# Bidirectional chunked mLSTM block with MLP and gated per-token embedding, float32

A Trainium2 kernel in Tile, and a series of changes to it. Each change is traced through the code, then its result is given.

Sixteen chunks of 128 tokens pass through input projections, a forward and a backward mLSTM recurrence, an output projection, an MLP and a gated embedding layer. Large matrix products run on the tensor engine with operands split into a high and a low F32R part, some of them in the seven-product form listed in `SEVEN`. Most intermediates live in rotating SBUF tags: `H` with `NH` slots, `O` with 7, `S` with 6; projections and backward states go through DRAM tensors such as `kq_d`, `og_d` and `cb_d`. The order of emission is set by lists of step names (`TR`, `ORDER_1`, `ORDER`, `ORDER_X`, `TAIL`) and by `weave`, `run` and `run7`. Tile adds the semaphores between engines and DMAs and gives each tile a slot at its first write.

## The inputs

The reference program's inputs, by name, type and shape:

~~~text
x: float32 [1, 2048, 1024]
p: float32 [1, 1, 2048, 256]
norm_mix: float32 [1, 1024]
norm_mlp: float32 [1, 1024]
norm_ple: float32 [1, 1024]
norm_final: float32 [1024]
mlstm_w_in: float32 [1, 1024, 3088]
mlstm_b_gates: float32 [1, 4, 4]
mlstm_head_norm: float32 [1, 1024]
mlstm_w_out: float32 [1, 1024, 1024]
pool_w_in: float32 [0, 1024, 1024]
pool_w_grp: float32 [0, 4, 256, 256]
pool_scale: float32 [0, 1024]
pool_w_out: float32 [0, 1024, 1024]
mlp_w1: float32 [1, 1024, 4096]
mlp_w2: float32 [1, 4096, 1024]
ple_w: float32 [1, 256, 1024]
ple_gate_w: float32 [1, 1024, 1024]
ple_gate_b: float32 [1, 1024]
~~~

## The kernel

This version passes the check below. Parts that the changes do not touch are left out, as marked.

~~~python
from contextlib import ExitStack
import concourse.bass as bass
import concourse.tile as tile
from concourse import mybir
from concourse.masks import make_identity
from concourse._compat import with_exitstack
F32 = mybir.dt.float32
F32R = mybir.dt.float32r
AF = mybir.ActivationFunctionType
ALU = mybir.AluOpType
AX = mybir.AxisListType
PSUM = bass.MemoryType.PSUM
DRAM = bass.MemoryType.DRAM
P = 128
S = 2048
D = 1024
KD = D // P
NC = S // P
H = 4
DK = 128
DV = 256
DVE = DV + 1
DVX = DV + 2
DFF = 4096
PLE = 256
EPS = 1e-6
NH = 39
NO = 7
QC, KC, VC, OC, GC = 0, 512, 1024, 2048, 3072
@with_exitstack
def hybrid_mlstm_kernel(
    ctx: ExitStack,
    tc: tile.TileContext,
    x: bass.AP,
    p: bass.AP,
    norm_mix: bass.AP,
    norm_mlp: bass.AP,
    norm_ple: bass.AP,
    norm_final: bass.AP,
# ... lines 40 to 49 left out
):
# ... lines 51 to 53 left out
    const = ctx.enter_context(tc.tile_pool(name="const", bufs=1))
    dram = ctx.enter_context(tc.tile_pool(name="dram", bufs=1, space=DRAM))
    psm = ctx.enter_context(tc.tile_pool(name="psm", bufs=1, space=PSUM))
    sb = ctx.enter_context(tc.tile_pool(name="sb", bufs=1))
    def ps_mm(name):
        return psm.tile([P, 512], F32, tag="mm", bufs=4, name=name)
    def ps_tr(name):
        return psm.tile([P, 512], F32, tag="tr", bufs=3, name=name)
    def ps_s(name):
        return psm.tile([P, 512], F32, tag="s", bufs=1, name=name)
    def Ht(name, shape, dt=F32):
        return sb.tile(shape, dt, tag="H", bufs=NH, name=name)
    def Ot(name, shape, dt=F32):
        return sb.tile(shape, dt, tag="O", bufs=NO, name=name)
    def St(name, shape, dt=F32):
        return sb.tile(shape, dt, tag="S", bufs=6, name=name)
    class Engine:
        def __init__(self, engine):
            self.engine, self.last, self.strict = engine, None, False
        def __getattr__(self, name):
            f = getattr(self.engine, name)
# ... lines 75 to 86 left out
    V, A, G, TE, SP = Engine(nc.vector), Engine(nc.scalar), nc.gpsimd, Engine(nc.tensor), nc.sync
# ... lines 88 to 95 left out
    def act(o_, i_, func, **kw):
        name = "sigmoid" if func == AF.Sigmoid else "exp_ln"
        if name == "exp_ln" and table["set"] != name:
            in_order(lambda: A.preload_act_table_set("natural_log_exp_and_others"))
        table["set"] = name
        in_order(lambda: A.activation(o_, i_, func, **kw))
    in_order(lambda: A.preload_act_table_set("natural_log_exp_and_others"))
    table["set"] = "exp_ln"
    ident = const.tile([P, P], F32, name="ident")
    make_identity(nc, ident)
    ones = const.tile([P, P], F32, name="ones")
    G.memset(ones, 1.0)
    gains = {nm: const.tile([P, KD], F32, name=f"g_{nm}") for nm in ("mix", "hn", "ple")}
    def gain_load(nm, g):
        SP.dma_start(gains[nm], g.rearrange("(k p) -> p k", p=P))
    kq_d = dram.tile([NC, P, 2, H, P], F32, name="kq_d")
    kt_d = dram.tile([NC * P, 4, P], F32, name="kt_d")
    g_d = dram.tile([NC, 16, P], F32, name="g_d")
    v_d = dram.tile([NC, P, D], F32, name="v_d")
    og_d = dram.tile([NC, P, KD, P], F32, name="og_d")
    cb_d = dram.tile([NC, P, 2, H, DVX], F32, name="cb_d")
    h1_d = dram.tile([NC, P, D], F32, name="h1_d")
    nm_d = dram.tile([NC, 2, H, P], F32, name="nm_d")
    in_d = dram.tile([NC, 2, H, P], F32, name="in_d")
    dc_d = dram.tile([P], F32, name="dc_d")
    def weave(main, side):
        n, done = len(main), 0
        for i, f in enumerate(main):
            upto = -(-(i + 1) * len(side) // n)
            for g in side[done:upto]:
                g()
            done = upto
            f()
    def split(hi, lo, src, eng=None):
        A.copy(hi, src)
        (eng or V).tensor_tensor(lo, src, hi.bitcast(F32), op=ALU.subtract)
    def rstd(ss, n, out=None):
        T = lambda nm: sb.tile([P, 8], F32, tag=nm, bufs=3, name=nm)[:, :n]
# ... lines 134 to 143 left out
    def small(nm, bufs=3):
        return sb.tile([P, 8], F32, tag=nm, bufs=bufs, name=nm)
# ... lines 146 to 149 left out
    class Weight:
        def __init__(self, src, shape):
            self.srcs = src if isinstance(src, list) else [src]
            self.shape = shape
        def dma(self, tile_=None):
            self.st = (tile_ or Ht)("wst", self.shape)
            at = 0
            for src in self.srcs:
                n = src.shape[-1]
                SP.dma_start(self.st[..., at:at + n], src)
                at += n
        def prep(self, eng=None, gain=None):
            self.hi = Ht("whi", self.shape, F32R)
            self.lo = Ht("wlo", self.shape, F32R)
            if gain is None:
                split(self.hi, self.lo, self.st, eng)
            else:
                A.activation(self.hi, self.st, AF.Copy, scale=gain)
                V.scalar_tensor_tensor(self.lo, self.st, gain, self.hi.bitcast(F32), op0=ALU.mult, op1=ALU.subtract)
            self.st = None
    def cols_w(w, c0, n=P):
        return Weight(w[:, c0:c0 + n].rearrange("(k p) n -> p k n", p=P), [P, KD, n])
    def rows_w(w, r0):
        return Weight(w[r0:r0 + P, :], [P, D])
    class Job:
        def __init__(self, groups, weights=(), side=()):
            self.groups, self.weights, self.side = groups, list(weights), list(side)
            self.ready = False
            self.at = [[] for _ in self.groups]
    def run(jobs):
        def dma(i):
            if i < len(jobs):
                for w in jobs[i].weights:
                    w.dma()
        for i, j in enumerate(jobs):
            if i == 0 and j.ready:
                dma(1)
            elif i == 0:
                dma(0)
                for w in j.weights:
                    w.prep()
                dma(1)
            dma(i + 2)
            nxt = [w.prep for w in jobs[i + 1].weights] if i + 1 < len(jobs) else []
            if any(j.at):
                for i, g in enumerate(j.groups):
                    for f in j.at[i] + (nxt if i == 0 else []) + [g]:
                        f()
            else:
                weave(j.groups, nxt + j.side)
    class Prep:
        order = staticmethod(lambda z: z.rearrange("p (j t) -> p j t", j=4))
        rows = staticmethod(lambda d, t: d[t])
        def __init__(self, load, gain, raws=None):
            self.load, self.gain = load, gain
            self.raw = raws
            self.hi, self.lo, self.pair = [None] * KD, [None] * KD, []
        def dma(self):
            if self.raw is None:
                self.raw = []
                for j in range(4):
                    t = Ot("raw", [P, D])
                    SP.dma_start(t, self.load(j))
                    self.raw.append(t)
# ... lines 214 to 223 left out
        def scale(self):
            r = rstd(self.ss[:, :4], 4)
            for j in range(4):
                V.tensor_scalar_mul(self.xs[j], self.raw[j], r[:, j:j + 1])
        def tr(self, k):
            pt = ps_tr("pt")
            for j in range(4):
# ... lines 231 to 236 left out
        def dma1(self, j):
            self.raw = self.raw or []
            t = Ot("raw", [P, D])
            SP.dma_start(t, self.load(j))
            self.raw.append(t)
# ... lines 242 to 274 left out
    def shuffle(dst, m, srcs, tile_=Ht):
# ... lines 276 to 278 left out
        for q in range(4):
            G.dma_start(dst[8 * m:8 * m + 8, :, q].rearrange("b i e -> i b e"),
                        y[32 * q:32 * q + 32].rearrange("i b j t -> i b (j t)"))
    def shuffled(src, m, tile_=Ht):
        z = tile_("z", [P, 2, 512])
        SP.dma_start(z, src[8 * m:8 * m + 8].rearrange("(k b) i q e -> (b i) k (q e)", b=4))
        return z
    def by_tile(z):
        return z.rearrange("p (q j t) -> p j q t", q=4, j=4)
# ... lines 288 to 290 left out
    class Early(Prep):
        order = staticmethod(by_tile)
        rows = staticmethod(lambda d, t: by_quad(d, t))
        def __init__(self, load, gain, name):
            super().__init__(load, gain)
            self.d = dram.tile([32, 32, 4, P], F32, name=name)
            self.z = [None] * 4
# ... lines 298 to 309 left out
        def get(self, m):
            self.z[m] = shuffled(self.d, m, Ot)
        def tr(self, k):
            t = Ht("xT", [P, 2, 512], F32R)
            g = self.gain[:, k:k + 1]
# ... lines 315 to 324 left out
    gcol = const.tile([P, P], F32, name="gcol")
    wcol = const.tile([P, P], F32, name="wcol")
    ecol = const.tile([P, P], F32, name="ecol")
    dcb = const.tile([P, P], F32, name="dcb")
    NF = DFF // P
    NQ = S // 256
    SEVEN = [("A11", "B11", 0), ("A12", "B21", 2), ("S2", "T2", 0), ("S1", "T1", 1), ("S3", "T3", 0),
             ("S4", "B22", 1), ("A22", "T4", 0)]
    sub_, add_ = ALU.subtract, ALU.add
    def products(A_, B_, n, after):
        ps = [None] * 3
        def product(i, an, bn, bk):
            def f():
                first = ps[bk] is None
                if first:
                    ps[bk] = (ps_mm, ps_mm, ps_tr)[bk]("p" + "abc"[bk])
                for k in range(n):
                    ah, al = A_.get(an, k)
                    bh, bl = B_.get(bn, k)
                    mm3(ps[bk], ah, al, bh, bl, first and k == 0, k == n - 1, skip_group_check=not first)
                after(i, ps[bk])
            return f
        return [product(i, *s) for i, s in enumerate(SEVEN)]
    def hi_lo(shape):
        n = 1
# ... lines 350 to 355 left out
    class Left:
        single = False
        def __init__(self, n):
            self.n, self.ops = n, {}
        def preps(self, eng, eng2=None):
            n, eng2 = self.n, eng2 or eng
            def alloc():
                if n > 2:
                    self.s = [Ht("sa", [P, 2, n, P]) for _ in range(2)]
                else:
                    t = Ht("sa", [P, 4, n, P])
                    self.s = [t[:, 0:2], t[:, 2:4]]
            def s12():
                alloc()
                (r1, r2), s = self.r, self.s[0]
                eng.tensor_tensor(s[:, 0], r1[:, :, P:], r2[:, :, P:], op=add_)
                eng.tensor_tensor(s[:, 1], s[:, 0], r1[:, :, :P], op=sub_)
            def s34():
                (r1, r2), s = self.r, self.s
                eng2.tensor_tensor(s[1][:, 0], r1[:, :, :P], r1[:, :, P:], op=sub_)
                eng2.tensor_tensor(s[1][:, 1], r2[:, :, :P], s[0][:, 1], op=sub_)
            def op(names, src, cut):
                def f():
                    t = src()
                    hl = hi_lo(t.shape)
                    split(hl[0], hl[1], t)
                    for i, nm in enumerate(names):
                        self.ops[nm] = lambda k, i=i: tuple(cut(x, i, k) for x in hl)
                return f
            by_col = lambda x, i, k: x[:, k, i * P:(i + 1) * P]
            by_row = lambda x, i, k: x[:, i, k]
            one = lambda x, i, k: x[:, k]
            if n > 2 and self.single:
                raw = lambda j, i: lambda: self.r[j][:, :, i * P:(i + 1) * P]
                src = {"A11": raw(0, 0), "A12": raw(1, 0), "A22": raw(1, 1), "S1": lambda: self.s[0][:, 0],
                       "S2": lambda: self.s[0][:, 1], "S3": lambda: self.s[1][:, 0], "S4": lambda: self.s[1][:, 1]}
                ops = [[op([an], src[an], one)] for an, _, _ in SEVEN]
                ops[0].insert(0, s12)
                ops[2].insert(0, s34)
                return ops
            return [s12, op(["A11"], lambda: self.r[0][:, :, :P], by_col),
                    op(["A12", "A22"], lambda: self.r[1], by_col), s34,
                    op(["S1", "S2"], lambda: self.s[0], by_row),
                    op(["S3", "S4"], lambda: self.s[1], by_row)]
        def get(self, nm, k):
            return self.ops[nm](k)
    class LeftW(Left):
        single = True
        def __init__(self, w, c0):
            super().__init__(4)
            self.w, self.c0 = w, c0
        def dma(self):
            self.r = []
            for j in range(2):
                t = Ot("wst", [P, 4, 256])
                SP.dma_start(t, self.w[j * 512:j * 512 + 512, self.c0:self.c0 + 256].rearrange("(k p) n -> p k n", p=P))
                self.r.append(t)
    class Right1:
        def __init__(self):
            self.z, self.ops = {}, {}
        def split(self, nm):
            for m in range(2):
                hl = hi_lo([P, 2, 512])
                split(hl[0], hl[1], self.z[nm, m])
                self.ops[nm, m] = hl
        def get(self, nm, k):
            hi, lo = self.ops[nm, k // 2]
            return hi[:, k % 2], lo[:, k % 2]
    class Job7:
        def __init__(self, left, B_, n, after, prep=None):
            self.left, self.groups = left, products(left, B_, n, after)
            self.prep = left.preps(V) if prep is None else prep
            self.side, self.post = [], [[] for _ in self.groups]
    LEAD = 3
    def run7(jobs, deep=None):
        def dma(i):
            if i < len(jobs):
                jobs[i].left.dma()
        def both(fs):
            def f():
                for h in fs:
                    h()
            return f
        for i, j in enumerate(jobs):
            nx = jobs[i + 1] if i + 1 < len(jobs) else None
            if i == 0:
                dma(1)
            ahead = [t for t in (i + 2, i + 3) if (t == i + 2 and (deep is None or t <= deep)) or
                     (t == i + 3 and deep is not None and t > deep)]
            main = [[g] + p_ for g, p_ in zip(j.groups, j.post)]
            if j.left.single:
                for at, fs in enumerate(j.prep[LEAD:]):
                    main[at][:0] = fs
            nxt = []
            if nx and nx.left.single:
                for at, fs in enumerate(nx.prep[:LEAD]):
                    main[7 - LEAD + at][:0] = fs
            elif nx:
                nxt = nx.prep
            for t in ahead:
                if t < len(jobs):
                    if jobs[t].left.single:
                        main[7 - LEAD].append(jobs[t].left.dma)
                    else:
                        dma(t)
            weave([both(fs) for fs in main], nxt + j.side)
    gt = {}
    def feat_group(w, pr, evac, c0, bank=ps_mm):
        def f():
            ps = bank("psf")
            for k in range(KD):
                mm3(ps, w.hi[:, k], w.lo[:, k], pr.hi[k], pr.lo[k], k == 0, k == KD - 1)
            evac(pr.order(ps), c0)
        return f
    def as_(like, t):
        return t.rearrange("p c (q t) -> p c q t", q=4) if len(like.shape) == 4 else t
    kty = {}
    def store(c, dst, src):
        (SP if c >= 8 else G).dma_start(dst, src)
    def k_shuffle(t, h, c0):
        for m in range(2):
# ... lines 477 to 486 left out
        def f(ps, c0):
            t = St("ev", [P, 4, P])
            tv = as_(ps, t)
            if qk == 0:
                A.activation(tv, ps, AF.Copy, scale=DK ** -0.5)
            else:
                V.tensor_copy(tv, ps)
            store(c0, kq_d[c0:c0 + 4, :, qk, h, :].rearrange("c p t -> p c t"), t)
            if qk == 0:
                k_shuffle(t, h, c0)
        return f
    def o_evac(j):
        def f(ps, c0):
            t = St("ev", [P, 4, P])
            act(as_(ps, t), ps, AF.Sigmoid)
            V.tensor_scalar_mul(t, t, gains["hn"][:, j:j + 1])
            store(c0, og_d[c0:c0 + 4, :, j, :].rearrange("c p t -> p c t"), t)
        return f
    def slab_job(prs, blk, col, evac, banks=(ps_mm, ps_mm)):
        w = cols_w(w_in, col)
        return Job([feat_group(w, prs[s], evac, blk * 8 + s * 4, banks[s]) for s in range(2)], [w])
    def v_groups(prs, blk, c0, n, ws, nk):
        gate = c0 + n == D
        def group(tt):
            first = blk == 1 and c0 == 0 and tt == 0
            pr, sl = prs[tt // 4], slice((tt % 4) * P, (tt % 4 + 1) * P)
            ps1 = []
            def high():
                ps = ps_mm("psv")[:, :n]
                ps1.append(ps)
                for k in range(KD):
                    for xk in (pr.hi, pr.lo):
                        TE.matmul(ps, xk[k][:, sl], ws[k // nk].hi[:, k % nk], start=k == 0 and xk is pr.hi, stop=False)
            def f():
                ps = ps1[0] if first else ps_mm("psv")[:, :n + 16 * gate]
                if first:
                    for k in range(KD):
                        TE.matmul(ps, pr.hi[k][:, sl], ws[k // nk].lo[:, k % nk], start=False, stop=k == KD - 1)
                else:
                    for k in range(KD):
                        w = ws[k // nk]
                        mm3(ps, pr.hi[k][:, sl], pr.lo[k][:, sl], w.hi[:, k % nk], w.lo[:, k % nk],
                            k == 0, k == KD - 1)
                t = St("ev", [P, 512])[:, :n]
                (A.copy if tt % 2 else V.tensor_copy)(t, ps[:, :n])
                store(blk * 8, pr.rows(v_d, blk * 8 + tt)[..., c0:c0 + n], t)
                if gate:
                    if tt == 0:
                        gt[blk] = sb.tile([P, 8, 16], F32, tag="gt", name="gt")
                    V.tensor_copy(gt[blk][:, tt], ps[:, n:])
# ... lines 537 to 547 left out
    def gate_rows(blk):
        pt = ps_tr("ptg")[:, :P]
        TE.transpose(pt, gt[blk].rearrange("p c g -> p (c g)"), ident)
        t = sb.tile([P, P], F32, tag="gr", name="gr")
# ... lines 552 to 561 left out
    def gate_bias():
        sm = gate_rc["sm"] = sb.tile([P, 16], F32, tag="gsm", name="sm")
# ... lines 564 to 568 left out
    def gate_prep():
# ... lines 570 to 578 left out
        I, F = z(4), z(5)
# ... lines 580 to 600 left out
        rec = sb.tile([64, 3, NC + 1], F32, tag="rec", name="rec")
# ... lines 602 to 644 left out
    def cols(t, d, c):
        return t.rearrange("p (d h c) -> p d h c", d=2, h=H)[:, d, :, c]
    def kt_load(c, tile_=St):
        t = tile_("kt", [P, 4, H, 32])
        SP.dma_start(t, kt_d[c * P:(c + 1) * P].rearrange("p a (h j) -> p a h j", h=H))
        return t
# ... lines 651 to 659 left out
    def v_load(c):
        t = Ht("vst", [P, D])
        SP.dma_start(t, v_d[c])
        return t.rearrange("p (h v) -> p h v", h=H)
    def v_split(t, eng=None, m=G):
        r = [Ht("vh", [P, H, DVX], F32R), Ht("vl", [P, H, DVX], F32R)]
        for hl in range(2):
            m.memset(r[hl][:, :, DV:DVX].bitcast(F32), 0.0)
        m.memset(r[0][:, :, DV:DV + 1].bitcast(F32), 1.0)
        split(r[0][:, :, 0:DV], r[1][:, :, 0:DV], t, eng)
        return r
# ... lines 671 to 682 left out
    def bwd_steps(c):
        s = {}
        def load():
            s["kt"] = kt_load(c, Ot)
            s["v"] = v_load(c)
        def one():
            s["vx"] = v_split(s["v"], m=V)
            s["wk"] = wk_of(s["kt"], 1, c)
# ... lines 691 to 697 left out
    ta_d = dram.tile([4, 2, P, 2, 512], F32, name="ta_d")
    class TokensA(Right1):
        def __init__(self, prs):
            super().__init__()
            self.prs = prs
# ... lines 703 to 711 left out
            def store(nm):
                G.dma_start(ta_d[int(nm[1]) - 1, m], s[nm])
# ... lines 714 to 723 left out
                def f():
                    new(nm)
                    for i in range(2):
                        t = s[nm][:, i]
                        if a[0] == "T":
                            for n_, x_ in enumerate(self.parts(b, 2 * m + i)):
                                V.tensor_tensor(t, s[a][:, i] if n_ == 0 else t, x_.bitcast(F32), op=sub_)
                        else:
                            h_, l_ = self.parts(a, 2 * m + i)
                            V.tensor_tensor(t, h_.bitcast(F32), s[b][:, i], op=sub_)
                            V.tensor_tensor(t, t, l_.bitcast(F32), op=add_)
                    store(nm)
# ... lines 736 to 741 left out
    def pair_job(B_, blk, col, finish, scale=None):
        e = {}
        def after(i, ps):
            t = St("ev", [P, 512])
            if i in (0, 2, 3, 6):
                if scale is None:
                    A.copy(t, ps)
                else:
                    A.activation(t, ps, AF.Copy, scale=scale)
                if i < 6:
                    e[i] = t
                else:
                    finish(t, 1, 0)
            else:
                t = e.pop({1: 0, 4: 3, 5: 2}[i])
                if scale is None:
                    V.tensor_tensor(t, ps, t, op=add_)
                else:
                    V.scalar_tensor_tensor(t, ps, scale, t, op0=ALU.mult, op1=add_)
                finish(t, *{1: (0, 0), 4: (1, 1), 5: (0, 1)}[i])
        left = LeftW(w_in, col)
        return Job7(left, B_, 4, after)
    def kq_pair(B_, blk, qk, hp):
        yy = {}
        def finish(t, i, l):
            h, c0 = 2 * hp + i, blk * 8 + 4 * l
            t = t.rearrange("p (c t) -> p c t", c=4)
            SP.dma_start(kq_d[c0:c0 + 4, :, qk, h, :].rearrange("c p t -> p c t"), t)
            if qk:
                return
            if l not in yy:
                yy[l] = [Ht("y", [P, 2, 8, 2, 32]), 0]
            y = yy[l][0]
            for m in range(2):
                V.transpose(y[:, m, :, i, :], t[:, 2 * m:2 * m + 2].rearrange("p c (b i) -> p (c b) i", i=32))
            yy[l][1] += 1
            if yy[l][1] == 2:
                for m in range(2):
                    for a in range(4):
                        G.dma_start(kt_d[(c0 + 2 * m) * P:(c0 + 2 * m + 2) * P, a, 64 * hp:64 * hp + 64].rearrange("(b i) e -> i b e", i=32),
                                    y[32 * a:32 * a + 32, m].rearrange("i b h j -> i b (h j)"))
        return pair_job(B_, blk, (QC if qk else KC) + hp * 256, finish, None if qk else DK ** -0.5)
    def o_pair(B_, blk, jp):
        def finish(t, i, l):
            j, c0 = 2 * jp + i, blk * 8 + 4 * l
            act(t, t, AF.Sigmoid)
            V.tensor_scalar_mul(t, t, gains["hn"][:, j:j + 1])
            SP.dma_start(og_d[c0:c0 + 4, :, j, :].rearrange("c p t -> p c t"), t.rearrange("p (c t) -> p c t", c=4))
        return pair_job(B_, blk, OC + jp * 256, finish)
    wo = [rows_w(w_out, k * P) for k in range(KD)]
    class Chunk:
        Cf = Cs = None
        ss, nss = None, H
        def __init__(self, c):
            self.c = c
        def dma(self):
            c = self.c
            self.kq = Ht("kq", [P, 2, H, P])
            SP.dma_start(self.kq, kq_d[c])
            self.mb = Ht("mb", [P, 2, H, P])
            SP.dma_start(self.mb, nm_d[c].partition_broadcast(P))
            self.ib = Ht("ib", [P, 2, H, P])
            SP.dma_start(self.ib, in_d[c].partition_broadcast(P))
        def dma1(self):
            c = self.c
            self.v = v_load(c)
            self.kt = kt_load(c)
            self.cb = None
            if c < NC - 1:
                self.cb = [Ht(nm, [P, H, DVX], F32R) for nm in ("Chi", "Clo")]
                for i in range(2):
                    G.dma_start(self.cb[i], cb_d[c, :, i].bitcast(F32R))
        def split_v(self):
            self.vx = v_split(self.v, V)
        def dma2(self):
            c = self.c
            self.og = Ot("og", [P, KD, P])
            SP.dma_start(self.og, og_d[c])
            self.xt = Ot("xt", [P, D])
            SP.dma_start(self.xt, x[c * P:(c + 1) * P, :])
        def scores(self):
            self.pS = ps_s("pS")
            for h in range(H):
                TE.matmul(self.pS[:, h * P:(h + 1) * P], self.kq[:, 0, h], self.kq[:, 1, h], start=True, stop=True)
        def pre(self):
            for d in range(2):
                G.tensor_tensor(self.ib[:, d], self.kq[:, 1], self.ib[:, d], op=ALU.mult)
        def exps(self):
            for d in range(2):
                for h in range(H):
                    i = d * 64 + h * NC + self.c
                    act(self.mb[:, d, h], self.mb[:, d, h], AF.Exp, bias=gcol[:, i:i + 1])
                sgn = 1 if d == 0 else -1
                G.affine_select(out=self.mb[:, d], in_=self.mb[:, d], pattern=[[0, H], [sgn, P]],
                                compare_op=ALU.is_ge, fill=0.0, base=0, channel_multiplier=-sgn)
        def weights(self):
            self.pT = [Ht("pTh", [P, 2, H, P], F32R), Ht("pTl", [P, 2, H, P], F32R)]
            for d in range(2):
                V.tensor_tensor(self.mb[:, d], self.pS.rearrange("p (h t) -> p h t", h=H), self.mb[:, d], op=ALU.mult)
                A.copy(self.pT[0][:, d], self.mb[:, d])
            for d in range(2):
                V.tensor_tensor(self.pT[1][:, d], self.mb[:, d], self.pT[0][:, d].bitcast(F32), op=ALU.subtract)
            self.nt = [None, None]
        def q_split(self):
            self.qs = [Ht("qsh", [P, 2, H, P], F32R), Ht("qsl", [P, 2, H, P], F32R)]
            split(self.qs[0], self.qs[1], self.ib, G)
        def wk_split(self):
            if self.c < NC - 1:
                self.wk = wk_of(self.kt, 0, self.c)
        def nums(self, d):
            C = Chunk.Cs if d == 0 else self.cb
            self.nt[d] = Ht("nt", [P, H, DVE])
            for h in range(H):
                pn = ps_mm("pn")[:, :DVX]
                mm3(pn, self.pT[0][:, d, h], self.pT[1][:, d, h], self.vx[0][:, h], self.vx[1][:, h], True, C is None)
                if C is not None:
                    mm3(pn, self.qs[0][:, d, h], self.qs[1][:, d, h], C[0][:, h], C[1][:, h], False, True)
                A.copy(self.nt[d][:, h], pn[:, :DVE])
        def state(self):
# ... lines 861 to 909 left out
    hid_d = dram.tile([NQ, P, 2, NF // 2, 256], F32, name="hid_d")
    x0_d = dram.tile([2, KD, P, 512], F32, name="x0_d")
    tz_d = dram.tile([4, 2, P, 2, 512], F32, name="tz_d")
    class Left1(LeftW):
        def __init__(self, f):
            super().__init__(w1, f * 256)
    class Left2(Left):
        def __init__(self, q, p0, n):
            super().__init__(n)
            self.q, self.p0 = q, p0
        def dma(self):
            n, p0 = self.n, self.p0
            if n > 2:
                self.r = []
                for c in range(2):
                    t = Ht("hst", [P, n, 256])
                    SP.dma_start(t, hid_d[self.q, :, c, p0:p0 + n])
                    self.r.append(t)
            else:
                t = Ht("hst", [P, 2, n, 256])
                self.r = [t[:, 0], t[:, 1]]
                SP.dma_start(t, hid_d[self.q, :, :, p0:p0 + n])
    class Right2:
        def __init__(self, p):
            self.p, self.ops = p, {}
        def dma(self):
            self.r = []
            for j in range(2):
                t = Ht("wst", [P, 2, 512])
                SP.dma_start(t, w2[(2 * self.p + j) * P:(2 * self.p + j + 1) * P, :].rearrange("p (l n) -> p l n", l=2))
                self.r.append(t)
        def preps(self):
# ... lines 942 to 946 left out
            def t34():
# ... lines 948 to 950 left out
                V.tensor_tensor(t[1][:, 1], r2[:, 0], t[0][:, 1], op=sub_)
            def op(names, src):
                def f():
                    t = src()
                    hl = hi_lo(t.shape)
                    split(hl[0], hl[1], t)
                    for i, nm in enumerate(names):
                        self.ops[nm] = tuple(x[:, i] if len(names) > 1 else x for x in hl)
                return f
# ... lines 960 to 962 left out
        def __init__(self, pairs):
            self.pairs = pairs
        def get(self, nm, k):
            return self.pairs[k].ops[nm]
    class Tokens0(Right1):
        rows = staticmethod(lambda d, t: d[t])
        def steps(self, t):
# ... lines 970 to 976 left out
            def norm(chunk):
                s["xs"] = Ht("xs", [P, D])
                V.scalar_tensor_tensor(s["xs"], s["raw"], chunk.rh[:, H:H + 1], rowc["mlp"], op0=ALU.mult, op1=ALU.mult)
            def tr():
                z = Ot("zt", [P, KD, P])
                for g4 in range(2):
# ... lines 983 to 990 left out
        def zload(self, nm):
            j, l = int(nm[1]) - 1, int(nm[2]) - 1
            for m in range(2):
# ... lines 994 to 996 left out
                self.z[nm, m] = t
        def sums(self, nm):
            z = self.z
            for m in range(2):
# ... lines 1001 to 1018 left out
    class Tokens1(Right1):
        rows = staticmethod(by_quad)
        def __init__(self):
            super().__init__()
            self.e = [Early_row(lambda j, s=s: h1_d[8 + s * 4 + j], None, f"mlp{s}_d") for s in range(2)]
        def at(self, nm, m, tile_=Ht):
            return shuffled(self.e[int(nm[2]) - 1].d, 2 * (int(nm[1]) - 1) + m, tile_)
        def sums(self, m):
            s = {}
            def load():
# ... lines 1029 to 1094 left out
    class Early_p:
        def __init__(self, t0):
            self.t0 = t0
            self.d = dram.tile([8, 32, 4, P], F32, name=f"p{t0}_d")
        def dma(self):
            self.raw = Ht("praw", [P, 4, PLE])
            if self.t0 >= NC // 2:
                SP.dma_start(self.raw, p[self.t0 * P:(self.t0 + 4) * P, :].rearrange("(j t) n -> t j n", t=P))
            else:
                for j in range(4):
                    SP.dma_start(self.raw[:, j], by_quad(p.rearrange("(c t) n -> c t n", t=P), self.t0 + j))
# ... lines 1106 to 1113 left out
    class Early_h:
        def __init__(self, t0):
            self.d = dram.tile([32, 32, 4, 64], F32, name=f"h2{t0}_d")
# ... lines 1117 to 1129 left out
    class Tok:
        def __init__(self, t, pt, e):
            self.t, self.pt, self.e = t, pt, e
# ... lines 1133 to 1135 left out
        def norm(self):
            ss, self.r = small("ss1"), small("rt", 4)[:, 0:1]
            A.activation(Ht("jn", [P, D]), self.h2, AF.Square, scale=1.0 / 32.0, accum_out=ss[:, 0:1])
            rstd(ss[:, :1], 1, self.r)
        def tr(self, i):
            if i == 0:
                self.hi, self.lo = Ht("xTh", [P, KD, P], F32R), Ht("xTl", [P, KD, P], F32R)
# ... lines 1143 to 1185 left out
    def x_tile(t):
        return x[t * P:(t + 1) * P, :]
    pa = {1: [Prep(lambda j, s=s: x_tile(8 + s * 4 + j), gains["mix"]) for s in range(2)],
          0: [Early(lambda j, s=s: x_tile(s * 4 + j), gains["mix"], f"mix{s}_d") for s in range(2)]}
    jobs = {}
    seq = []
    for b in (1, 0):
        jobs[b, "v"] = v_jobs(pa[b], b)
        if b == 1:
            continue
        jobs[b, "k"] = [slab_job(pa[b], b, KC + h * P, kq_evac(0, h)) for h in range(H)]
        jobs[b, "q"] = [slab_job(pa[b], b, QC + h * P, kq_evac(1, h), (ps_mm, (ps_tr, ps_mm)[b])) for h in range(H)]
        jobs[b, "o"] = [slab_job(pa[b], b, OC + j * P, o_evac(j)) for j in range(KD)]
    o, q = jobs[0, "o"], jobs[0, "q"]
    qa = Job([j.groups[0] for j in q], [w for j in q for w in j.weights])
    qb = Job([j.groups[1] for j in q])
    fin = Job([], o[6].weights + o[7].weights)
    xa = TokensA(pa[1])
    kp, qp, op_ = [[f(xa, 1, *x_) for x_ in xs_] for f, xs_ in (
        (kq_pair, [(0, 0), (0, 1)]), (kq_pair, [(1, 0), (1, 1)]), (o_pair, [(0,), (1,), (2,), (3,)]))]
    pairs1 = kp + qp + op_
    seq = [jobs[0, "v"][1], jobs[0, "v"][0]] + jobs[0, "k"] + o[:6] + [qa, fin]
    strict(V, A, TE)
    v0 = jobs[1, "v"][0]
    v0.ready = True
    p0 = pa[1][0]
    p0.dma1(0)
    row1 = const.tile([1, D], F32, name="row1")
    SP.dma_start(row1, norm_mix[0].unsqueeze(0))
    halves = [slice(n * 512, (n + 1) * 512) for n in range(2)]
    rowc["mix"] = []
    for sl in halves:
        pb_ = ps_mm("prow")
        TE.matmul(pb_, ones[0:1], row1[:, sl], start=True, stop=True)
        rowc["mix"].append((pb_, sl))
    v0.weights[0].dma()
    p0.dma1(1)
    for w in v0.weights[1:]:
        w.dma()
    p0.dma1(2)
# ... lines 1226 to 1230 left out
    rowc["mix"] = [(row, slice(0, D))]
    v0.weights[0].prep()
    p0.tr1(0)
    v0.weights[1].prep()
    v0.weights[2].prep()
    p0.norm1(1)
    v0.weights[3].prep()
    v0g = list(v0.groups)
    v0g[0]()
# ... lines 1240 to 1247 left out
    gain_load("mix", norm_mix[0])
    gain_load("hn", head_norm[0])
    p0.tr1(2)
    p0.norm1(3)
# ... lines 1252 to 1279 left out
    for i, fs in enumerate(([w0[0].prep, w0[1].prep] + t0[:2], t0[2:6], t0[6:] + [w0[2].prep, lambda: w0[3].dma(Ot)], t1[:2] + [lambda: w0[4].dma(Ot)],
                            t1[2:], [w0[3].prep], [w0[4].prep])):
        f2.post[i] += fs
    u1, u0 = jobs[0, "v"]
    u0.groups = [lambda: weave(u0g[:4], pa[0][1].trs())] + (u0g := list(u0.groups))[4:9] + [
        lambda: gate_rows(0)] + u0g[9:10] + [gate_prep] + u0g[10:]
    bw = []
    for c in range(NC - 1, 0, -1):
        bw.append(bwd_steps(c))
    steps = [bw[0][0]]
    for i, s in enumerate(bw):
        nl = bw[i + 1][0] if i + 1 < len(bw) else (lambda: None)
        steps += [lambda s=s, nl=nl: (nl(), s[1]()), s[2]]
    o = jobs[0, "o"]
    u1g = list(u1.groups)
    u1.groups = [u1g[0], steps[0], u1g[1], lambda: gate_col("w", wcol), u1g[2], steps[1], u1g[3],
                 lambda: weave(u1g[4:], [steps[2], lambda: (gate_col("g", gcol), gate_col("em", ecol))] + steps[3:8])]
    slots = [j.at[i] for j in jobs[0, "k"][:3] + o[:6] + [qa] for i in range(2)]
    for i in (4, 10, 16):
        slots[i:i] = [slots[i]]
    for at, f in zip(slots, steps[8:]):
        at.append(f)
    assert len(slots) == len(steps) - 8
    ch = [Chunk(c) for c in range(NC)]
    ORDER = "n0 d1 s e T S p1 q n1 d2 k w sl m v d o0 o1 me".split()
    def step(c, nm):
        nx = ch[c + 1] if c + 1 < NC else None
        n2 = ch[c + 2] if c + 2 < NC else None
        f = {"d2": ch[c].dma2, "n0": lambda: ch[c].nums(0), "n1": lambda: ch[c].nums(1), "s": ch[c].state,
             "sl": ch[c].state_lo, "m": ch[c].norm, "me": ch[c].norm_end}
        if c > 0:
            f |= {"o0": lambda: ch[c - 1].out(0), "o1": lambda: ch[c - 1].out(1), "T": ch[c - 1].transposes}
        if nx:
            f |= {"d1": nx.dma1, "S": nx.scores, "k": nx.wk_split, "e": nx.exps, "w": nx.weights,
                  "q": nx.q_split, "v": nx.split_v}
            f |= {"p1": nx.pre}
        if n2:
            f |= {"d": n2.dma, "p": n2.pre}
        return f.get(nm, lambda: None)
    TR = (
        "D1 a0 D c0 o6a a1 o6b o7a v0 p0 S0 a2 o7b b0 c1 e0 d_ S k0 w0 a3 q0 b1 c2 p_ a4 n0 c3 e s d1 d2 sl k w a5 "
        "n1 v b2 q m d c4 a6 me b3 c5 p a7").split()
    z = ch[0]
    tr = {"o6a": o[6].groups[0], "o6b": o[6].groups[1], "o7a": o[7].groups[0], "o7b": o[7].groups[1], "D": z.dma, "D1": z.dma1, "p0": z.pre, "v0": z.split_v,
          "e0": z.exps, "S0": z.scores, "k0": z.wk_split, "w0": z.weights, "q0": z.q_split,
          "d_": ch[1].dma, "p_": ch[1].pre}
    tr |= {f"b{i}": g for i, g in enumerate(qb.groups)}
    tr |= {f"a{i}": w.dma for i, w in enumerate(wo)} | {f"c{i}": w.prep for i, w in enumerate(wo)}
    fin.groups = [tr[nm] if nm in tr else step(0, nm) for nm in TR]
    run([v0, vj])
    run7(pairs1)
    jobs[0, "v"][1].ready = True
    run(seq)
    x0, x1 = Tokens0(), Tokens1()
    up = [[up_job(b, (x0, x1)[b], f) for f in range(NF // 2)] for b in range(2)]
    def row_load(nm, src):
        rowc[nm] = Ht(f"row_{nm}", [P, D])
        SP.dma_start(rowc[nm], src.partition_broadcast(P))
    XC = 5
    tp = {c: x0.steps(c - XC) for c in range(XC, XC + 8)}
    tp[XC][0] = lambda f=tp[XC][0]: (row_load("mlp", norm_mlp[0]), f())
    ORDER_1 = "n0 d1 s e T c6 S n1 d2 k w c7 q sl m v d o0 o1 me".split()
    ORDER_X = "n0 d1 s e xq T S p1 q n1 xt d2 k xl w sl m v d o0 o1 me xn".split()
    for c in range(1, NC - 1):
        for nm in ORDER_X if {c, c - 1, c - 2} & set(tp) else ORDER if c > 1 else ORDER_1:
            if nm == "xl" and c in tp:
                tp[c][0]()
            elif nm == "xq" and c - 1 in tp:
                if c - 1 > XC:
                    tp[c - 1][1](ch[c])
            elif nm == "xn" and c - 1 in tp:
                tp[c - 1][2](ch[c])
            elif nm == "xt" and c - 2 in tp:
                tp[c - 2][3]()
            elif nm in ("c6", "c7"):
                wo[int(nm[1])].prep()
            elif nm[0] != "x":
                if nm == "sl" and c - 1 == XC:
                    tp[XC][1](ch[c])
                step(c, nm)()
    TAIL = "d2 W n1 Z1 Z3 T n0 Z2 Z4 o0 m me P1 X1 o1 P2 T15 U3 U1 X2 U2 X3".split()
    l = ch[NC - 1]
    u0 = up[0][0]
    extra = {"T15": l.transposes, "W": u0.left.dma,
             "P1": lambda: [f() for fs in u0.prep[:2] for f in fs], "P2": lambda: [f() for fs in u0.prep[2:LEAD] for f in fs],
             "X1": lambda: x0.split("B11"), "X2": lambda: x0.split("B21"), "X3": lambda: x0.split("T2")}
    extra |= {f"Z{i}": lambda nm=nm: x0.zload(nm) for i, nm in ((1, "B11"), (2, "B21"), (3, "B12"), (4, "B22"))}
    extra |= {f"U{i}": lambda i=i: x0.sums(f"T{i}") for i in (1, 2, 3)}
    for nm in TAIL:
        extra[nm]() if nm in extra else step(NC - 1, nm)()
    order = [bn for _, bn, _ in SEVEN]
    for i, nm in enumerate(order[3:]):
        u0.post[i].append(lambda nm=nm: x0.split(nm))
    u0.post[1].insert(0, lambda: x0.sums("T4"))
    u0.post[0][:0] = [lambda: l.out(0), lambda: l.out(1)]
    side = [lambda: row_load("mlp", norm_mlp[0])] + [f for e in x1.e for f in e.early()]
    side += [f for m in range(2) for f in x1.sums(m)]
    for i, f in enumerate(side):
        up[0][1 + i * 12 // len(side)].side.append(f)
    lastu = up[0][-1]
    up[0][-2].side += [lambda: x1.zload(order[0]), lambda: x1.zload(order[1])]
    for i, nm in enumerate(order):
        lastu.post[i].append(lambda nm=nm: x1.split(nm))
        if i + 2 < 7:
            lastu.post[i].insert(0, lambda nm=order[i + 2]: x1.zload(nm))
    ENTER = [0, 0, 4, 8, 10, 13, 16, 19, 21, 24, 27, 29, 32, 35, 40, 40]
    pairs = [Right2(i) for i in range(NF // 2)]
# ... lines 1387 to 1389 left out
    for i in range(2, NF // 2):
        e0, e1 = ENTER[i - 1], ENTER[i]
        if i >= NF // 2 - 2:
            e0, e1 = (35, 38) if i == NF // 2 - 2 else (38, 40)
        down[max(e0 - 1, 0)].side.append(pairs[i].dma)
        steps = pairs[i].preps()
        for j, f in enumerate(steps):
            down[e0 + j * (e1 - e0) // len(steps)].side.append(f)
    for pr in pairs[:2]:
        up[1][-2].side.append(pr.dma)
        up[1][-1].side += pr.preps()
    pp = [Early_p(t) for t in (0, 4, 8, 12)]
# ... lines 1402 to 1418 left out
    for t in range(NC):
# ... lines 1420 to 1422 left out
        if t == 0:
# ... lines 1424 to 1427 left out
            pg1 = toks[t].pg
            wpl[0].prep()
            wpl[1].prep()
            toks[t].pg = pg0
        g, i = t // 4 + 1, t % 4
# ... lines 1433 to 1448 left out
        if t % 2 and t + 4 < NC:
            for m in range(2):
                eh[t // 2 + 2].put(m, (toks[t + 3].h2, toks[t + 4].h2))
        if t % 2 == 0 and t >= 2 and t + 2 < NC:
            eh[t // 2 + 1].get()
    toks[NC - 1].fin()
_INS = ["x", "p", "norm_mix", "norm_mlp", "norm_ple", "norm_final", "mlstm_w_in", "mlstm_b_gates",
        "mlstm_head_norm", "mlstm_w_out", "mlp_w1", "mlp_w2", "ple_w", "ple_gate_w", "ple_gate_b"]
def kernel(**inputs):
    import numpy as _np
    import concourse.bacc as _bacc
    from concourse.bass_utils import run_bass_kernel_spmd as _run
    nc = _bacc.Bacc("TRN2", target_bir_lowering=False, num_devices=1)
    arrays, args = {}, []
    for name in _INS:
        a = _np.ascontiguousarray(inputs[name])
        arrays[f"in_{name}"] = a
        args.append(nc.dram_tensor(f"in_{name}", a.shape, mybir.dt.from_np(a.dtype), kind="ExternalInput").ap())
    o = nc.dram_tensor("out_0", (1, S, D), F32, kind="ExternalOutput").ap()
    with tile.TileContext(nc) as tc:
        hybrid_mlstm_kernel(tc, *args, o)
    r = _run(nc, [arrays], core_ids=[0])
    return r.results[0]["out_0"]
~~~

## The check

Each version is built for the chip and then run in the instruction-level simulator with its race detector on. The run must end, and the outputs must be finite and agree with the reference within bounds. A version can fail by a data race (a PSUM bank conflict among them), a semaphore race, a deadlock, NaN or inf, wrong values, a read of memory that it has not written, or a refusal by the build. The simulator fills memory that was never written with NaN and refuses most reads of bytes that still belong to an earlier tile. Tile gives a tile its slot at its first write; tiles of one tag take their slots in the order in which the code first writes them, while other ready work may be reordered; a deadlock over slots is found when the kernel is built.

## Change 1, to the kernel above

~~~diff
--- before.py
+++ after.py
@@ -24,7 +24,7 @@
 DFF = 4096
 PLE = 256
 EPS = 1e-6
-NH = 39
+NH = 43
 NO = 7
 QC, KC, VC, OC, GC = 0, 512, 1024, 2048, 3072
 @with_exitstack
@@ -793,7 +793,7 @@
         Cf = Cs = None
         ss, nss = None, H
         def __init__(self, c):
-            self.c = c
+            self.c, self.cb = c, None
         def dma(self):
             c = self.c
             self.kq = Ht("kq", [P, 2, H, P])
@@ -807,10 +807,12 @@
             self.v = v_load(c)
             self.kt = kt_load(c)
             self.cb = None
-            if c < NC - 1:
+        def dma_c(self):
+            if self.c < NC - 1:
                 self.cb = [Ht(nm, [P, H, DVX], F32R) for nm in ("Chi", "Clo")]
-                for i in range(2):
-                    G.dma_start(self.cb[i], cb_d[c, :, i].bitcast(F32R))
+                with tc.issue_after(self.sel.ins):
+                    for i in range(2):
+                        G.dma_start(self.cb[i], cb_d[self.c, :, i].bitcast(F32R))
         def split_v(self):
             self.vx = v_split(self.v, V)
         def dma2(self):
@@ -832,8 +834,9 @@
                     i = d * 64 + h * NC + self.c
                     act(self.mb[:, d, h], self.mb[:, d, h], AF.Exp, bias=gcol[:, i:i + 1])
                 sgn = 1 if d == 0 else -1
-                G.affine_select(out=self.mb[:, d], in_=self.mb[:, d], pattern=[[0, H], [sgn, P]],
-                                compare_op=ALU.is_ge, fill=0.0, base=0, channel_multiplier=-sgn)
+                self.sel = G.affine_select(out=self.mb[:, d], in_=self.mb[:, d], pattern=[[0, H], [sgn, P]],
+                                           compare_op=ALU.is_ge, fill=0.0, base=0, channel_multiplier=-sgn)
+            self.dma_c()
         def weights(self):
             self.pT = [Ht("pTh", [P, 2, H, P], F32R), Ht("pTl", [P, 2, H, P], F32R)]
             for d in range(2):
@@ -1210,7 +1213,7 @@
     v0.ready = True
     p0 = pa[1][0]
     p0.dma1(0)
-    row1 = const.tile([1, D], F32, name="row1")
+    row1 = Ht("row1", [P, D])[0:1]
     SP.dma_start(row1, norm_mix[0].unsqueeze(0))
     halves = [slice(n * 512, (n + 1) * 512) for n in range(2)]
     rowc["mix"] = []
@@ -1458,7 +1461,7 @@
     import numpy as _np
     import concourse.bacc as _bacc
     from concourse.bass_utils import run_bass_kernel_spmd as _run
-    nc = _bacc.Bacc("TRN2", target_bir_lowering=False, num_devices=1)
+    nc = _bacc.Bacc("TRN2", target_bir_lowering=False, num_devices=1, dynamic_dma_scratch_size=4096)
     arrays, args = {}, []
     for name in _INS:
         a = _np.ascontiguousarray(inputs[name])
~~~

The change moves the `cb_d` loads from `dma1` into `dma_c`, called at the end of `exps`, raises `NH` to 43, puts `row1` in the `H` tag and sets the DMA scratch to 4096. Two things are to be checked: whether each chunk's `cb` names its loaded `Chi`/`Clo` tiles when `nums(1)` reads it, and whether the 43 `H` slots fit and free in first-write order.

`step` maps "d1" to `nx.dma1` and "e" to `nx.exps`. In `ORDER`, `ORDER_1` and `ORDER_X`, d1 stands before e, so `self.cb = None` runs before `dma_c` assigns the tiles. For chunk 0, `TR` has D1 before e0. For chunk 1, however, `TR` reads "n0 c3 e s d1 d2": at e, `exps` calls `dma_c` and `self.cb` becomes `Chi` and `Clo`; at d1, `dma1` sets it back to None.

In step 1, `nums(1)` takes `C` from `self.cb` and finds None. The first `mm3` closes the group, and the `mm3` of `self.qs` with `C` is never emitted. The backward state entering chunk 1 is lost for tokens 128 to 255.

The slots are no obstacle. A `Chi` tile is 4 × 258 × 4 = 4,128 bytes, so four more slots cost 16,512 bytes per partition, 128 more than the 12,288 given up by the scratch and the 4,096 by `row1`. The `H`, `O` and `S` slots then take 218,464 of 225,280 bytes, which leaves 6,816 for the constants and small tiles. `issue_after` puts the loads behind `affine_select`, which needs tiles written earlier. The kernel ends, with chunk 1's numerator short of one addend.

Verdict: it gives wrong values.

Result: the version gave wrong values.

~~~text
output 0 (1, 2048, 1024): relative error 2.995e-02 (under 2e-2 is asked for); farthest at (0, 254, 688): 2.0055699348449707 for -0.14099004864692688
~~~

## Change 2, to the kernel above

This one passes the check and is taken as given; some later changes start from it.

~~~diff
--- before.py
+++ after.py
@@ -24,7 +24,7 @@
 DFF = 4096
 PLE = 256
 EPS = 1e-6
-NH = 39
+NH = 43
 NO = 7
 QC, KC, VC, OC, GC = 0, 512, 1024, 2048, 3072
 @with_exitstack
@@ -793,7 +793,7 @@
         Cf = Cs = None
         ss, nss = None, H
         def __init__(self, c):
-            self.c = c
+            self.c, self.cb = c, None
         def dma(self):
             c = self.c
             self.kq = Ht("kq", [P, 2, H, P])
@@ -806,11 +806,12 @@
             c = self.c
             self.v = v_load(c)
             self.kt = kt_load(c)
-            self.cb = None
-            if c < NC - 1:
+        def dma_c(self):
+            if self.c < NC - 1:
                 self.cb = [Ht(nm, [P, H, DVX], F32R) for nm in ("Chi", "Clo")]
-                for i in range(2):
-                    G.dma_start(self.cb[i], cb_d[c, :, i].bitcast(F32R))
+                with tc.issue_after(self.sel.ins):
+                    for i in range(2):
+                        G.dma_start(self.cb[i], cb_d[self.c, :, i].bitcast(F32R))
         def split_v(self):
             self.vx = v_split(self.v, V)
         def dma2(self):
@@ -832,8 +833,9 @@
                     i = d * 64 + h * NC + self.c
                     act(self.mb[:, d, h], self.mb[:, d, h], AF.Exp, bias=gcol[:, i:i + 1])
                 sgn = 1 if d == 0 else -1
-                G.affine_select(out=self.mb[:, d], in_=self.mb[:, d], pattern=[[0, H], [sgn, P]],
-                                compare_op=ALU.is_ge, fill=0.0, base=0, channel_multiplier=-sgn)
+                self.sel = G.affine_select(out=self.mb[:, d], in_=self.mb[:, d], pattern=[[0, H], [sgn, P]],
+                                           compare_op=ALU.is_ge, fill=0.0, base=0, channel_multiplier=-sgn)
+            self.dma_c()
         def weights(self):
             self.pT = [Ht("pTh", [P, 2, H, P], F32R), Ht("pTl", [P, 2, H, P], F32R)]
             for d in range(2):
@@ -1210,7 +1212,7 @@
     v0.ready = True
     p0 = pa[1][0]
     p0.dma1(0)
-    row1 = const.tile([1, D], F32, name="row1")
+    row1 = Ht("row1", [P, D])[0:1]
     SP.dma_start(row1, norm_mix[0].unsqueeze(0))
     halves = [slice(n * 512, (n + 1) * 512) for n in range(2)]
     rowc["mix"] = []
@@ -1458,7 +1460,7 @@
     import numpy as _np
     import concourse.bacc as _bacc
     from concourse.bass_utils import run_bass_kernel_spmd as _run
-    nc = _bacc.Bacc("TRN2", target_bir_lowering=False, num_devices=1)
+    nc = _bacc.Bacc("TRN2", target_bir_lowering=False, num_devices=1, dynamic_dma_scratch_size=4096)
     arrays, args = {}, []
     for name in _INS:
         a = _np.ascontiguousarray(inputs[name])
~~~

## Change 3, on top of change 2

~~~diff
--- before.py
+++ after.py
@@ -386,13 +386,12 @@
             by_row = lambda x, i, k: x[:, i, k]
             one = lambda x, i, k: x[:, k]
             if n > 2 and self.single:
-                raw = lambda j, i: lambda: self.r[j][:, :, i * P:(i + 1) * P]
-                src = {"A11": raw(0, 0), "A12": raw(1, 0), "A22": raw(1, 1), "S1": lambda: self.s[0][:, 0],
-                       "S2": lambda: self.s[0][:, 1], "S3": lambda: self.s[1][:, 0], "S4": lambda: self.s[1][:, 1]}
-                ops = [[op([an], src[an], one)] for an, _, _ in SEVEN]
-                ops[0].insert(0, s12)
-                ops[2].insert(0, s34)
-                return ops
+                sums = {"S1": lambda: self.s[0][:, 0], "S2": lambda: self.s[0][:, 1],
+                        "S3": lambda: self.s[1][:, 0], "S4": lambda: self.s[1][:, 1]}
+                sop = {nm: op([nm], f, one) for nm, f in sums.items()}
+                return [[s12, op(["A11"], lambda: self.r[0][:, :, :P], one)],
+                        [op(["A12", "A22"], lambda: self.r[1], by_col)],
+                        [s34, sop["S2"]], [sop["S1"]], [sop["S3"]], [sop["S4"]]]
             return [s12, op(["A11"], lambda: self.r[0][:, :, :P], by_col),
                     op(["A12", "A22"], lambda: self.r[1], by_col), s34,
                     op(["S1", "S2"], lambda: self.s[0], by_row),
@@ -455,7 +454,7 @@
             for t in ahead:
                 if t < len(jobs):
                     if jobs[t].left.single:
-                        main[7 - LEAD].append(jobs[t].left.dma)
+                        main[6].append(jobs[t].left.dma)
                     else:
                         dma(t)
             weave([both(fs) for fs in main], nxt + j.side)
@@ -785,10 +784,11 @@
         def finish(t, i, l):
             j, c0 = 2 * jp + i, blk * 8 + 4 * l
             act(t, t, AF.Sigmoid)
-            V.tensor_scalar_mul(t, t, gains["hn"][:, j:j + 1])
             SP.dma_start(og_d[c0:c0 + 4, :, j, :].rearrange("c p t -> p c t"), t.rearrange("p (c t) -> p c t", c=4))
         return pair_job(B_, blk, OC + jp * 256, finish)
     wo = [rows_w(w_out, k * P) for k in range(KD)]
+    def wo_prep(k):
+        wo[k].prep(None, gains["hn"][:, k:k + 1])
     class Chunk:
         Cf = Cs = None
         ss, nss = None, H
@@ -806,6 +806,7 @@
             c = self.c
             self.v = v_load(c)
             self.kt = kt_load(c)
+            self.cb = None
         def dma_c(self):
             if self.c < NC - 1:
                 self.cb = [Ht(nm, [P, H, DVX], F32R) for nm in ("Chi", "Clo")]
@@ -1326,7 +1327,7 @@
           "e0": z.exps, "S0": z.scores, "k0": z.wk_split, "w0": z.weights, "q0": z.q_split,
           "d_": ch[1].dma, "p_": ch[1].pre}
     tr |= {f"b{i}": g for i, g in enumerate(qb.groups)}
-    tr |= {f"a{i}": w.dma for i, w in enumerate(wo)} | {f"c{i}": w.prep for i, w in enumerate(wo)}
+    tr |= {f"a{i}": w.dma for i, w in enumerate(wo)} | {f"c{i}": lambda i=i: wo_prep(i) for i in range(KD)}
     fin.groups = [tr[nm] if nm in tr else step(0, nm) for nm in TR]
     run([v0, vj])
     run7(pairs1)
@@ -1354,7 +1355,7 @@
             elif nm == "xt" and c - 2 in tp:
                 tp[c - 2][3]()
             elif nm in ("c6", "c7"):
-                wo[int(nm[1])].prep()
+                wo_prep(int(nm[1]))
             elif nm[0] != "x":
                 if nm == "sl" and c - 1 == XC:
                     tp[XC][1](ch[c])
~~~

The change regroups `LeftW` preps into six steps, issues `left.dma` at `main[6]`, drops the `hn` multiply in `o_pair`, scales `wo` through `wo_prep`, and sets `cb` in `dma1`. Two things are to be checked: whether `cb` holds `Chi`/`Clo` at `nums(1)` for every order of `dma1` and `exps`, and whether `gains["hn"]` enters each chunk's output exactly once.

`exps` ends with `self.dma_c()`, which sets `cb` to `Chi` and `Clo`, while `dma1` now sets `self.cb = None`. In `ORDER`, `ORDER_1` and `ORDER_X`, d1 precedes e, and in `TR` D1 precedes e0, so the tiles survive there. For chunk 1, `TR` has "e s d1": `exps` of chunk 1 assigns the tiles, then its `dma1` erases them. At n1 of step 1, `C` is None, so `nums(1)` emits only the product of `pT` and `vx`. The product of `qs` with the backward state is missing for tokens 128 to 255.

`o_pair` serves block 1 and no longer multiplies by `gains["hn"]`; `wo_prep` supplies the factor for all eight blocks, so chunks 8 to 15 get it once. `o_evac` serves block 0 and keeps its `V.tensor_scalar_mul` line. Chunks 0 to 7 therefore carry the gain in `og_d` and again in `wo`, a second fault. In chunk 1 the lost addend is met first: n1 runs in step 1, and `out` of that chunk runs in step 2.

Verdict: it gives wrong values.

Result: the version gave wrong values.

~~~text
output 0 (1, 2048, 1024): relative error 3.622e-02 (under 2e-2 is asked for); farthest at (0, 254, 688): 2.0022668838500977 for -0.14098939299583435
~~~

## Change 4, on top of change 2

~~~diff
--- before.py
+++ after.py
@@ -386,13 +386,12 @@
             by_row = lambda x, i, k: x[:, i, k]
             one = lambda x, i, k: x[:, k]
             if n > 2 and self.single:
-                raw = lambda j, i: lambda: self.r[j][:, :, i * P:(i + 1) * P]
-                src = {"A11": raw(0, 0), "A12": raw(1, 0), "A22": raw(1, 1), "S1": lambda: self.s[0][:, 0],
-                       "S2": lambda: self.s[0][:, 1], "S3": lambda: self.s[1][:, 0], "S4": lambda: self.s[1][:, 1]}
-                ops = [[op([an], src[an], one)] for an, _, _ in SEVEN]
-                ops[0].insert(0, s12)
-                ops[2].insert(0, s34)
-                return ops
+                sums = {"S1": lambda: self.s[0][:, 0], "S2": lambda: self.s[0][:, 1],
+                        "S3": lambda: self.s[1][:, 0], "S4": lambda: self.s[1][:, 1]}
+                sop = {nm: op([nm], f, one) for nm, f in sums.items()}
+                return [[s12, op(["A11"], lambda: self.r[0][:, :, :P], one)],
+                        [op(["A12", "A22"], lambda: self.r[1], by_col)],
+                        [s34, sop["S2"]], [sop["S1"]], [sop["S3"]], [sop["S4"]]]
             return [s12, op(["A11"], lambda: self.r[0][:, :, :P], by_col),
                     op(["A12", "A22"], lambda: self.r[1], by_col), s34,
                     op(["S1", "S2"], lambda: self.s[0], by_row),
@@ -455,7 +454,7 @@
             for t in ahead:
                 if t < len(jobs):
                     if jobs[t].left.single:
-                        main[7 - LEAD].append(jobs[t].left.dma)
+                        main[6].append(jobs[t].left.dma)
                     else:
                         dma(t)
             weave([both(fs) for fs in main], nxt + j.side)
@@ -499,7 +498,6 @@
         def f(ps, c0):
             t = St("ev", [P, 4, P])
             act(as_(ps, t), ps, AF.Sigmoid)
-            V.tensor_scalar_mul(t, t, gains["hn"][:, j:j + 1])
             store(c0, og_d[c0:c0 + 4, :, j, :].rearrange("c p t -> p c t"), t)
         return f
     def slab_job(prs, blk, col, evac, banks=(ps_mm, ps_mm)):
@@ -785,10 +783,11 @@
         def finish(t, i, l):
             j, c0 = 2 * jp + i, blk * 8 + 4 * l
             act(t, t, AF.Sigmoid)
-            V.tensor_scalar_mul(t, t, gains["hn"][:, j:j + 1])
             SP.dma_start(og_d[c0:c0 + 4, :, j, :].rearrange("c p t -> p c t"), t.rearrange("p (c t) -> p c t", c=4))
         return pair_job(B_, blk, OC + jp * 256, finish)
     wo = [rows_w(w_out, k * P) for k in range(KD)]
+    def wo_prep(k):
+        wo[k].prep(None, gains["hn"][:, k:k + 1])
     class Chunk:
         Cf = Cs = None
         ss, nss = None, H
@@ -1354,7 +1353,7 @@
             elif nm == "xt" and c - 2 in tp:
                 tp[c - 2][3]()
             elif nm in ("c6", "c7"):
-                wo[int(nm[1])].prep()
+                wo_prep(int(nm[1]))
             elif nm[0] != "x":
                 if nm == "sl" and c - 1 == XC:
                     tp[XC][1](ch[c])
~~~

The change regroups the `LeftW` preps into six steps, issues `left.dma` at `main[6]`, removes the `hn` multiply from `o_evac` and `o_pair`, and calls `wo_prep` for `c6` and `c7`. Two things are to be checked: whether all eight `wo` blocks are prepared with their `gains["hn"]` column, and whether the joint `A12`/`A22` split is ready before, and held through, its products.

`o_evac` and `o_pair` now store the bare sigmoid in `og_d`, so the head gain has to come from `wo`. `Weight.prep` multiplies by a gain only when one is passed; with `gain is None` it calls `split` on the raw block. `c6` and `c7` in `ORDER_1` call `wo_prep`, which passes `gains["hn"][:, k:k + 1]`. The names c0 to c5 in `TR` are still looked up in `tr`, where `f"c{i}": w.prep` is a bound method called without arguments. Blocks 0 to 5, rows 0 to 767 of `w_out`, thus get no gain, and only rows 768 to 1023 do. Six of eight blocks lose the head gain for every token.

The joint split holds. It is prep 1, which `run7` puts at `main[5]` of the preceding job, while its readers are products 1 and 6 of the job itself. `by_col` gives `A12` columns 0 to 127 and `A22` columns 128 to 255, and `self.ops` keeps both parts until product 6. The operands are right; the output projection is not.

Verdict: it gives wrong values.

Result: the version gave wrong values.

~~~text
output 0 (1, 2048, 1024): relative error 2.500e-02 (under 2e-2 is asked for); farthest at (0, 1213, 487): -0.23251745104789734 for 0.5482006072998047
~~~

## Change 5, on top of change 2

~~~diff
--- before.py
+++ after.py
@@ -455,7 +455,7 @@
             for t in ahead:
                 if t < len(jobs):
                     if jobs[t].left.single:
-                        main[7 - LEAD].append(jobs[t].left.dma)
+                        main[6].append(jobs[t].left.dma)
                     else:
                         dma(t)
             weave([both(fs) for fs in main], nxt + j.side)
~~~

The change makes `run7` append a later single job's `left.dma` to `main[6]` rather than to `main[7 - LEAD]`. Two things are to be checked: whether the `wst` tiles, in their new place among the `O` tiles' first writes, always get a slot that earlier readers release, and whether each job's `left.r` is set before the first prep that reads it.

`LeftW.dma` first-writes two `O` tiles per job, and the tag has seven slots. The last reader of job t's pair is the split of `A22`, prep 6, which `run7` places at `main[3]` of job t. With two jobs of lead, the load now closes `main[6]` of job t−2. By then job t−2's own pair has been read at its `main[3]`, so at most the pairs of t−1 and t are live: no more than four tiles. The lead of three that `deep` allows goes only to down jobs, whose `left.dma` writes `H` tiles. Each pair's use of its slots starts two products later than at `main[7 - LEAD]`, which is `main[4]`, and ends at the same reader. So at no point of the code are more `O` tiles live than before, and no `O` tile finds fewer slots free there.

The first reader of job t's `left.r` is `s12`, prep 0, prefixed to `main[4]` of job t−1. `run7` weaves all of job t−2 before it starts job t−1, so `self.r` is set by then, and Tile orders the read after the DMA. Job 1 is loaded by `dma(1)` at `i == 0`, a line left as it was.

Verdict: it passes the check.

Result: the version passed the check.

## Change 6, on top of change 5

~~~diff
--- before.py
+++ after.py
@@ -386,13 +386,12 @@
             by_row = lambda x, i, k: x[:, i, k]
             one = lambda x, i, k: x[:, k]
             if n > 2 and self.single:
-                raw = lambda j, i: lambda: self.r[j][:, :, i * P:(i + 1) * P]
-                src = {"A11": raw(0, 0), "A12": raw(1, 0), "A22": raw(1, 1), "S1": lambda: self.s[0][:, 0],
-                       "S2": lambda: self.s[0][:, 1], "S3": lambda: self.s[1][:, 0], "S4": lambda: self.s[1][:, 1]}
-                ops = [[op([an], src[an], one)] for an, _, _ in SEVEN]
-                ops[0].insert(0, s12)
-                ops[2].insert(0, s34)
-                return ops
+                sums = {"S1": lambda: self.s[0][:, 0], "S2": lambda: self.s[0][:, 1],
+                        "S3": lambda: self.s[1][:, 0], "S4": lambda: self.s[1][:, 1]}
+                sop = {nm: op([nm], f, one) for nm, f in sums.items()}
+                return [[s12, op(["A11"], lambda: self.r[0][:, :, :P], one)],
+                        [op(["A12", "A22"], lambda: self.r[1], by_col)],
+                        [s34, sop["S2"]], [sop["S1"]], [sop["S3"]], [sop["S4"]]]
             return [s12, op(["A11"], lambda: self.r[0][:, :, :P], by_col),
                     op(["A12", "A22"], lambda: self.r[1], by_col), s34,
                     op(["S1", "S2"], lambda: self.s[0], by_row),
@@ -785,10 +784,11 @@
         def finish(t, i, l):
             j, c0 = 2 * jp + i, blk * 8 + 4 * l
             act(t, t, AF.Sigmoid)
-            V.tensor_scalar_mul(t, t, gains["hn"][:, j:j + 1])
             SP.dma_start(og_d[c0:c0 + 4, :, j, :].rearrange("c p t -> p c t"), t.rearrange("p (c t) -> p c t", c=4))
         return pair_job(B_, blk, OC + jp * 256, finish)
     wo = [rows_w(w_out, k * P) for k in range(KD)]
+    def wo_prep(k):
+        wo[k].prep(None, gains["hn"][:, k:k + 1])
     class Chunk:
         Cf = Cs = None
         ss, nss = None, H
@@ -1326,7 +1326,7 @@
           "e0": z.exps, "S0": z.scores, "k0": z.wk_split, "w0": z.weights, "q0": z.q_split,
           "d_": ch[1].dma, "p_": ch[1].pre}
     tr |= {f"b{i}": g for i, g in enumerate(qb.groups)}
-    tr |= {f"a{i}": w.dma for i, w in enumerate(wo)} | {f"c{i}": w.prep for i, w in enumerate(wo)}
+    tr |= {f"a{i}": w.dma for i, w in enumerate(wo)} | {f"c{i}": lambda i=i: wo_prep(i) for i in range(KD)}
     fin.groups = [tr[nm] if nm in tr else step(0, nm) for nm in TR]
     run([v0, vj])
     run7(pairs1)
@@ -1354,7 +1354,7 @@
             elif nm == "xt" and c - 2 in tp:
                 tp[c - 2][3]()
             elif nm in ("c6", "c7"):
-                wo[int(nm[1])].prep()
+                wo_prep(int(nm[1]))
             elif nm[0] != "x":
                 if nm == "sl" and c - 1 == XC:
                     tp[XC][1](ch[c])
~~~

The change regroups the `LeftW` preps into six steps with one split for `A12` and `A22`, drops the `hn` multiply in `o_pair`, and prepares every `wo` block through `wo_prep`. Two things are to be checked: whether every operand in `SEVEN` is split before its product under `LEAD`, and whether `og_d` from both `o_evac` and `o_pair` meets `gains["hn"]` exactly once.

`preps` now returns six lists. `run7` prefixes the first three, with `s12` and `A11`, the pair `A12` and `A22`, then `s34` and `S2`, to `main[4]`, `main[5]` and `main[6]` of the preceding job. The other three, `S1`, `S3` and `S4`, go before products 0, 1 and 2 of the job itself. `SEVEN` uses `S1`, `S3` and `S4` at products 3, 4 and 5, and `A22` at 6, so every operand is split in time. `by_col` cuts the joint tile into columns 0 to 127 and 128 to 255.

`wo_prep` now serves c0 to c5 through `tr` and `c6`, `c7` in step 1, so all eight blocks of `wo` carry `gains["hn"]`. Block 1 goes through `o_pair(xa, 1, ...)`, which stores the bare sigmoid for chunks 8 to 15: one factor. Block 0 goes through `jobs[0, "o"]` and `o_evac`, which still runs `V.tensor_scalar_mul(t, t, gains["hn"][:, j:j + 1])` before its store. Chunks 0 to 7 thus meet the gain in `og_d` and again in `wo`, and tokens 0 to 1023 are scaled by its square.

Verdict: it gives wrong values.

Result: the version gave wrong values.

~~~text
output 0 (1, 2048, 1024): relative error 2.042e-02 (under 2e-2 is asked for); farthest at (0, 313, 843): 0.9920539259910583 for 0.27322959899902344
~~~
